# A change to a kernel

A Trainium2 kernel in raw Bass. Each change is traced through the code before it is run; then its result is given, and at the end why.

## The inputs

From the reference program:

~~~python
D_MODEL = 1024
BATCH = 1
SEQ = 512
DEPTH = 1
PLE_DIM = 256
D_MIX = D_MODEL
CONV_CH = D_MIX // 2
CONV_GROUPS = 8
CONV_WIDTH = 31
ATTN_WIDTH = D_MIX - CONV_CH
HEAD_DIM = 64
N_HEADS = ATTN_WIDTH // HEAD_DIM
ROT_DIM = HEAD_DIM // 4
ROPE_THETA = 500000.0
MOBA_BLOCK = 256
MOBA_TOPK = 3
Q_CHUNK = 16
N_GROUPS = 4
EXPERTS_PER_GROUP = 8
N_EXPERTS = N_GROUPS * EXPERTS_PER_GROUP
TOPK_IN_GROUP = 2
D_EXPERT = D_MODEL // 4
IN_COLS = 2 * CONV_CH + 3 * ATTN_WIDTH
EPS = 1e-6
kernel_name = 'hymba_conformer_moba_hmoe_block'
_drawn_inputs = setup_inputs
def setup_inputs(seed: int = 0) -> dict:
    key = jax.random.key(seed)
    ks = jax.random.split(key, 24)
    f32 = jnp.float32
    nrm = lambda k, shape, s: jax.random.normal(k, shape, f32) * s
    L = DEPTH
    return {
        'x': nrm(ks[0], (BATCH, SEQ, D_MODEL), 1.0),
        'p': nrm(ks[1], (DEPTH, BATCH, SEQ, PLE_DIM), 1.0),
        'g_mix': 1.0 + nrm(ks[2], (L, D_MODEL), 0.02),
        'w_in': nrm(ks[3], (L, D_MODEL, IN_COLS), D_MODEL ** -0.5),
        'w_dw': nrm(ks[4], (L, CONV_WIDTH, CONV_CH), CONV_WIDTH ** -0.5),
        'b_dw': nrm(ks[5], (L, CONV_CH), 0.02),
        'conv_ln_g': 1.0 + nrm(ks[6], (L, CONV_CH), 0.02),
        'conv_ln_b': nrm(ks[7], (L, CONV_CH), 0.02),
        'beta_conv': 1.0 + nrm(ks[8], (L, CONV_CH), 0.02),
        'beta_attn': 1.0 + nrm(ks[9], (L, ATTN_WIDTH), 0.02),
        'w_out': nrm(ks[10], (L, D_MIX, D_MODEL), D_MIX ** -0.5),
        'g_ffn': 1.0 + nrm(ks[11], (L, D_MODEL), 0.02),
        'w_group': nrm(ks[12], (L, D_MODEL, N_GROUPS), D_MODEL ** -0.5),
        'b_group': nrm(ks[13], (L, N_GROUPS), 0.01),
        'w_erouter': nrm(ks[14], (L, N_GROUPS, D_MODEL, EXPERTS_PER_GROUP), D_MODEL ** -0.5),
        'b_erouter': nrm(ks[15], (L, N_GROUPS, EXPERTS_PER_GROUP), 0.01),
        'w_gate': nrm(ks[16], (L, N_EXPERTS, D_MODEL, D_EXPERT), D_MODEL ** -0.5),
        'w_up': nrm(ks[17], (L, N_EXPERTS, D_MODEL, D_EXPERT), D_MODEL ** -0.5),
        'w_down': nrm(ks[18], (L, N_EXPERTS, D_EXPERT, D_MODEL), D_EXPERT ** -0.5),
        'g_ple': 1.0 + nrm(ks[19], (L, D_MODEL), 0.02),
        'w_ple_gate': nrm(ks[20], (L, D_MODEL, D_MODEL), D_MODEL ** -0.5),
        'b_ple_gate': nrm(ks[21], (L, D_MODEL), 0.02),
        'w_ple_proj': nrm(ks[22], (L, PLE_DIM, D_MODEL), PLE_DIM ** -0.5),
        'g_final': 1.0 + nrm(ks[23], (D_MODEL,), 0.02),
    }
def setup_inputs(seed=0):
    import zlib
    import numpy as np
    out = dict(_drawn_inputs(seed))
    spreads = {}
    factors = {'conv_ln_g': 10.525,
     'conv_ln_b': 11.102,
     'beta_conv': 11.3,
     'beta_attn': 10.546,
     'b_group': 31.334,
     'b_erouter': 34.079,
     'g_ple': 64.0,
     'b_ple_gate': 64.0,
     'g_final': 8.495,
     'g_ffn': 4.983}
    for name, (base, spread) in spreads.items():
        noise = np.random.default_rng([zlib.crc32(name.encode()), seed]).standard_normal(out[name].shape)
        drawn = base * np.exp(spread * noise) if base else spread * noise
        out[name] = __import__('jax').numpy.asarray(drawn.astype(out[name].dtype))
    for name, factor in factors.items():
        out[name] = (out[name] * factor).astype(out[name].dtype)
    return out
~~~

## The kernel

This version passes the check below. Parts that the changes do not touch are left out, as marked.

~~~python
from contextlib import ExitStack
import concourse.bass as bass
import concourse.mybir as mybir
import numpy as np
F32 = mybir.dt.float32
F32R = mybir.dt.float32r
I32 = mybir.dt.int32
BF16 = mybir.dt.bfloat16
ALU = mybir.AluOpType
ACT = mybir.ActivationFunctionType
AX = mybir.AxisListType
P = 128
D = 1024
S = 512
TT = S // P
DK = D // P
CH = 512
CM = CH // P
NH = 8
DH = 64
TAPS = 31
GLU2, GLU3, TURN, EARLY = 20, 34, 57, 71
TAPS_BY = (78, 85, 92, 99) + tuple(range(100, 112))
EPS = 1e-6
NG, NE, EG = 4, 32, 8
NR = NG + NE
F = 256
FK = F // P
BIG, SMALL = 96, 32
PARTS = tuple((lo, lo + SMALL, lo // BIG) for lo in range(0, P, SMALL))
FIXED = 3
SLOTS = 3
STRAIGHT = NE // 2 - 2
DOWN_PARTS = (2, 2, 4)
PAIRS = NE // 2
SORTED = PAIRS - FIXED
MIDDLE = SORTED - 0.5
LARGE = 1.0e6
MOST = PAIRS + 18
HALVES = MOST // 2
LISTS = MOST + 2
STEPS = (S - SMALL + P - 1) // P
PD = 256
PK = PD // P
NOWHERE = 4 * S
ROOTS = 3 * TT + 2
LAST_RS = 2 * TT + 2
FAR = 3.0e38
ROT, THETA = 16, 500000.0
C_ID, C_UP, C_ROT, C_IOTA = 0, P, 2 * P, 3 * P
C_MASK = 4 * P
C_COS = C_MASK + S
C_SIN = C_COS + S
C_RANK = C_SIN + S
C_GRP = C_RANK + NE
C_TOK = C_GRP + NG
C_ROW = C_TOK + 2 * TT
C_THR = C_ROW + 2 * TT
C_TWO = C_THR + STEPS
C_KEY = C_TWO + HALVES - PAIRS // 2
C_FIX = C_KEY + NE
C_WANT = C_FIX + NE
C_COL = C_WANT + NE
C_NUM = C_COL + 2
C_END = C_NUM + 4 * TT
PM = TAPS + 4
Q_BETA = CM * PM
Q_MIX, Q_FFN, Q_PLE = Q_BETA + CM, Q_BETA + CM + DK, Q_BETA + CM + 2 * DK
Q_RB = Q_BETA + CM + 3 * DK
Q_END = Q_RB + 1
def constants():
# ... lines 72 to 89 left out
    c[:, C_TOK:C_TOK + 2 * TT] = NOWHERE - np.tile(tok, (1, 2))
# ... lines 91 to 102 left out
    c[:, C_NUM + 1:C_NUM + 4 * TT:2] = NOWHERE // P - 1 - np.tile(np.arange(TT), 2)[None, :]
    return c
class Banks:
    def __init__(self, full, free):
        self.full, self.free = full, free
        self.place, self.count = {}, [0] * len(full)
    def use(self, name, bank):
        self.count[bank] += 1
        self.place[name] = (bank, self.count[bank])
    def bank(self, name):
        return self.place[name][0]
    def wait_full(self, eng, name):
        b, n = self.place[name]
        eng.wait_ge(self.full[b], n)
    def wait_free(self, eng, name):
        b, n = self.place[name]
        if n > 1:
            eng.wait_ge(self.free[b], n - 1)
    def wait_emptied(self, eng, name):
        b, n = self.place[name]
        eng.wait_ge(self.free[b], n)
# ... lines 124 to 166 left out
def build(nc, x, w_in, w_out, w_r, w_gate, w_up, w_down, w_pg, w_pp, pT, b_pg, g_final, prm, cst, out):
    ctx = ExitStack()
    with ctx:
        def sb(name, shape, dt=F32):
            return ctx.enter_context(nc.sbuf_tensor(name, shape, dt))
        def over(name, start, lo, k, n):
            return nc.alloc_sbuf_tensor_at(name, [P, k, n], F32R, offset=start + 4 * lo)
        def sem(name):
            return ctx.enter_context(nc.semaphore(name))
        rows_d = nc.dram_tensor("rows_d", [S, D], F32).ap()
        x1_d = nc.dram_tensor("x1_d", [S, D], F32).ap()
        y_d = nc.dram_tensor("y_d", [2 * S, D], F32).ap()
        bias_d = nc.dram_tensor("bias_d", [NR, 1], F32).ap()
# ... lines 180 to 205 left out
        lg = sb("lg", [P, TT, NR])
        rt = sb("rt", [P, 8, TT, NE])
        hot = sb("hot", [P, 2, TT, NE])
        sm = sb("sm", [P, 8, TT])
# ... lines 210 to 226 left out
        ycur = sb("ycur", [P, 2], I32)
        def ar(lo, n):
            return arena[:, lo:lo + n]
        ident = c[:, C_ID:C_ID + P]
# ... lines 231 to 249 left out
        U = S + TAPS - 1
# ... lines 251 to 253 left out
        free = 5120
        cmp8 = rt[:, 1, 0, 0:2 * TT * STEPS].rearrange("p (j g) -> p j g", j=2 * TT)
        passhot = ar(free, 2 * TT * LISTS).rearrange("p (j g) -> p j g", j=2 * TT)
        numhot = ar(free + 2 * TT * LISTS, 4 * TT * LISTS).rearrange("p (j a g) -> p j a g", j=2 * TT, a=2)
# ... lines 258 to 264 left out
        flat = [wring[:, s].rearrange("p a n -> p (a n)") for s in range(2)]
        win = [flat[i // 3][:, (i % 3) * 4096:(i % 3 + 1) * 4096].rearrange("p (k n) -> p k n", k=DK)
               for i in (0, 1, 3, 0, 2)]
        woc = flat[1][:, 4096:8192].rearrange("p (m n) -> p m n", m=CM)
# ... lines 269 to 288 left out
        def raw_to(r):
            m = 2 * (r // 4) + r % 2
            return (qT if r % 4 < 2 else kT)[:, m, :]
        def slot_of(n):
            return n % SLOTS if n < STRAIGHT else (STRAIGHT % SLOTS, (STRAIGHT + 1) % SLOTS)[n % 2]
        def aside(n, a):
            return isinstance(n, int) and n == SLOTS and a == 0
        def up_aside():
            return xs[:].rearrange("p t n -> p (t n)").rearrange("p (w k n) -> p w k n", w=2, k=DK)
        def up_w(w, a):
            words = wring[:, w, a, 0:4096] if w < 2 else (mix[:, 0:4096], ar(10240, 4096))[a]
            return words.rearrange("p (w k n) -> p w k n", w=2, k=DK)
        def dn_w(w, a):
            words = wring[:, w, a, 4096:6144] if w < 2 else ar(8192, FK * D)
            return words.rearrange("p (k n) -> p k n", k=FK)
        def dn_cols(w, a, k, half):
            cols = slice(half * 512, (half + 1) * 512)
            if (w, a) != (2, 1):
                return dn_w(w, a)[:, k, cols]
            if (k, half) == (1, 1):
                return lnr[:, :]
            return c[:, C_MASK + k * D + half * 512:C_MASK + k * D + (half + 1) * 512]
        pb = [ctx.enter_context(nc.psum_tensor(f"bank{i}", [P, 512], F32)) for i in range(8)]
        banks = Banks([sem(f"bank_full{i}") for i in range(8)], [sem(f"bank_free{i}") for i in range(8)])
        plan_banks(banks)
        def bk(name):
            return pb[banks.bank(name)]
        def filled(ins, name):
            ins.then_inc(banks.full[banks.bank(name)], 1)
        def emptied(ins, name):
            ins.then_inc(banks.free[banks.bank(name)], 1)
        x_loaded = [sem(f"x_loaded{t}") for t in range(TT)]
        x_again = sem("x_again")
        hT_hi_ready = sem("hT_hi_ready")
        win_hi_ready = [sem(f"win_hi_ready{i}") for i in range(5)]
        win_lo_ready = [sem(f"win_lo_ready{i}") for i in range(5)]
        win_loaded = [sem(f"win_loaded{i}") for i in range(5)]
        woc_loaded, woa_loaded = sem("woc_loaded"), sem("woa_loaded")
        ident_loaded = sem("ident_loaded")
        const_loaded = sem("const_loaded")
        wr_loaded = sem("wr_loaded")
        eps_set = sem("eps_set")
        prm_loaded = sem("prm_loaded")
        ple_loaded = sem("ple_loaded")
        x1_stored, x1_loaded = sem("x1_stored"), sem("x1_loaded")
        aside_loaded = sem("aside_loaded")
        pg_loaded = [sem(f"pg_loaded{h}") for h in range(2)]
        bias_loaded = sem("bias_loaded")
        last_loaded = sem("last_loaded")
        pads_set = sem("pads_set")
        root_ready = sem("root_ready")
        xn_ready = sem("xn_ready")
        tap_done = sem("tap_done")
        rows_taken = [sem(f"rows_taken{g}") for g in range(2)]
        turned = sem("turned")
        rows_back = [sem(f"rows_back{g}") for g in range(2)]
        sq_added = sem("sq_added")
        csq_added = sem("csq_added")
        wr_scaled = sem("wr_scaled")
# ... lines 348 to 406 left out
        out_stored = sem("out_stored")
        def wait(eng, s, v):
            if not isinstance(v, int) or v > 0:
                eng.wait_ge(s, v)
        def number(eng, ap, least, most):
            return eng.value_load(ap, min_val=least, max_val=most)
        def all_passes(eng, one):
            for s in range(2):
                one(s, s, 0)
            eng.wait_ge(plan_ready, 1)
            half = number(eng, halves[0:1, 0:1], PAIRS // 2, HALVES)
            with eng.Fori(1, half) as i:
                for s in range(2):
                    one(2 * i + s, s, i)
            return half
        block = ctx.enter_context(nc.Block())
        @block.sync
        def _(sp):
            for t in range(TT):
                sp.dma_start(xs[:, t, :], x[t * P:(t + 1) * P, :]).then_inc(x_loaded[t], 16)
            w_in_k = w_in.rearrange("(p k) n -> p k n", k=DK)
            for i in (0, 1, 2, 4):
                sp.dma_start(win[i], w_in_k[:, :, i * 512:(i + 1) * 512]).then_inc(win_loaded[i], 16)
            sp.dma_start(c[:, P:C_MASK], cst[:, P:C_MASK]).then_inc(const_loaded, 16)
            sp.dma_start(c[:, C_MASK:C_END], cst[:, C_MASK:C_END]).then_inc(const_loaded, 16)
            sp.dma_start(wr[:], w_r.rearrange("(p k) n -> p k n", k=DK)).then_inc(wr_loaded, 16)
            banks.wait_full(sp, ("val", CM - 1))
            sp.dma_start(win[3], w_in_k[:, :, 3 * 512:4 * 512]).then_inc(win_loaded[3], 16)
            def take_rows(g):
                if g == 0:
                    banks.wait_emptied(sp, ("val", CM - 1))
                for j in range(4):
                    banks.wait_emptied(sp, ("raw", 4 * g + j))
                    for hh in range(2):
                        sp.dma_start(rows16[g][32 * j + ROT * hh:32 * j + ROT * (hh + 1), :],
                                     raw_to(4 * g + j)[hh * DH:hh * DH + ROT, :]).then_inc(rows_taken[g], 16)
            def put_rows(g):
                sp.wait_ge(turned, 2 * g + 2)
                for j in range(4):
                    for hh in range(2):
                        sp.dma_start(raw_to(4 * g + j)[hh * DH:hh * DH + ROT, :],
                                     rows16[g][32 * j + ROT * hh:32 * j + ROT * (hh + 1), :]).then_inc(rows_back[g], 16)
            take_rows(0)
            put_rows(0)
            sp.wait_ge(prm_loaded, 16)
            sp.dma_start(bias_d, pr[0:NR, Q_RB:Q_RB + 1]).then_inc(rbias_stored, 16)
            banks.wait_full(sp, ("v", TT - 1))
            sp.dma_start(woc, w_out[0:CH, :].rearrange("(m p) n -> p m n", p=P)).then_inc(woc_loaded, 16)
# ... lines 455 to 460 left out
            def expert(g, a):
                if isinstance(g, int) and g < FIXED:
                    return 2 * g + a
                return number(sp, order[0:1, bass.ds(g, 1), a], 0, NE - 1)
            def load_up(w, n, a):
                for i, src in enumerate((w_gate, w_up)):
                    sp.dma_start(up_w(w, a)[:, i],
                                 src[bass.ds(expert(n, a), 1)].rearrange("e (p k) n -> p (e k) n", k=DK)
                                 ).then_inc(up_loaded[w], 16)
            def load_down(w, n, a):
                src = w_down[bass.ds(expert(n, a), 1)].rearrange("e (p k) n -> p (e k) n", k=FK)
                if (w, a) != (2, 1):
                    sp.dma_start(dn_w(w, a), src).then_inc(dn_loaded[w], 16)
                    return
                sp.dma_start(c[:, C_MASK:C_MASK + D], src[:, 0, :]).then_inc(dn_loaded[w], 16)
                sp.dma_start(c[:, C_MASK + D:C_MASK + D + 512], src[:, 1, 0:512]).then_inc(dn_loaded[w], 16)
                sp.dma_start(lnr[:, :], src[:, 1, 512:D]).then_inc(dn_loaded[w], 16)
# ... lines 478 to 507 left out
            def reload(n, w, last):
                sp.wait_ge(up_done, last + 1)
                sp.sem_inc(sp_go, 1)
                for a in range(2):
                    if not aside(n, a):
                        load_up(w, n, a)
                sp.wait_ge(down_done, last + 1)
                sp.sem_inc(sp_go, 1)
                for a in range(2):
                    load_down(w, n, a)
# ... lines 518 to 565 left out
        def _(pool):
            for m in range(CM):
                cols = slice(m * P, (m + 1) * P)
                for j in range(2):
                    pool.wait_ge(win_hi_ready[j], m + 1)
                    pool.tensor_tensor(win_lo[j][:, :, cols], win[j][:, :, cols], win_hi[j][:, :, cols].bitcast(F32),
                                       ALU.subtract).then_inc(win_lo_ready[j], 1)
            def split_mix(w, whole, m):
                pool.wait_ge(mix_hi_ready[w], m + 1)
                pool.tensor_tensor(mix_lo[w][:, m, :], whole[:, m, :], mix_hi[w][:, m, :].bitcast(F32),
                                   ALU.subtract).then_inc(mix_lo_ready[w], 1)
# ... lines 577 to 593 left out
            def gather(n, s, h):
                wait(pool, xgT_full, n - 1)
                pool.sem_inc(pool_go, 1)
                wait(pool, gathered[s], 16 * h)
                pool.sem_inc(pool_go, 1)
                pool.tensor_copy(tcur[:, s:s + 1], tlist[:, 0, bass.ds(n, 1)]).then_inc(tcur_ready, 1)
                pool.wait_ge(tcur_ready, n - 1)
                pool.sem_inc(pool_go, 1)
                pool.indirect_dma_start(xg[:, s, :], None, rows_d,
                                        bass.IndirectOffsetOnAxis(ap=tcur[:, s:s + 1], axis=0),
                                        bounds_check=S - 1, oob_is_err=False).then_inc(gathered[s], 16)
            def scatter(n, s, h):
                pool.wait_ge(ya_ready, n + 1)
                pool.sem_inc(pool_go, 1)
                pool.wait_ge(yd_ready, n + 1)
                pool.sem_inc(pool_go, 1)
                wait(pool, y_stored[s], 16 * h)
                pool.sem_inc(pool_go, 1)
                pool.tensor_copy(ycur[:, s:s + 1], tlist[:, 1, bass.ds(n, 1)]).then_inc(ycur_ready, 1)
                pool.wait_ge(ycur_ready, n + 1)
                pool.sem_inc(pool_go, 1)
                pool.indirect_dma_start(y_d, bass.IndirectOffsetOnAxis(ap=ycur[:, s:s + 1], axis=0), yb[:, s, :], None,
                                        bounds_check=2 * S - 1, oob_is_err=False).then_inc(y_stored[s], 16)
            pool.wait_ge(xg_cleared, 1)
            pool.wait_ge(first_ready, 1)
            for s in range(2):
                pool.indirect_dma_start(xg[:, s, :], None, rows_d,
                                        bass.IndirectOffsetOnAxis(ap=tfirst[:, s:s + 1], axis=0),
                                        bounds_check=S - 1, oob_is_err=False).then_inc(gathered[s], 16)
# ... lines 623 to 627 left out
                    gather(2 * i + s, s, i)
                    scatter(2 * i + s - 2, s, i - 1)
            before = number(pool, halves[0:1, 1:2], PAIRS // 2 - 1, HALVES - 1)
            gather(2 * before + 2, 0, before + 1)
            for s in range(2):
                scatter(2 * before + s, s, before)
        @block.scalar
        def _(act):
            act.dma_start(c[:, 0:P], cst[:, 0:P]).then_inc(ident_loaded, 16)
            act.dma_start(pr[:], prm).then_inc(prm_loaded, 16)
            act.wait_ge(eps_set, 1)
            act.activation(unused[:], eps[:], ACT.Sqrt)
            def mean_root(which, t, unused):
                act.activation(unused, xs[:, t, :], ACT.Square, accum_out=sq[:, which, t:t + 1]).then_inc(root_ready, 1)
                act.wait_ge(root_ready, 2 * (which * TT + t) + 1)
                act.activation(ss[:, which, t:t + 1], sq[:, which, t:t + 1], ACT.Sqrt, scale=1.0 / D, bias=eps[:]).then_inc(root_ready, 1)
            for t in range(TT):
                act.wait_ge(x_loaded[t], 16)
                mean_root(0, t, junk0)
            act.wait_ge(prm_loaded, 16)
            def split_in(i, m):
                if m == 0:
                    act.wait_ge(win_loaded[i], 16)
                cols = slice(m * P, (m + 1) * P)
                act.activation(win_hi[i][:, :, cols], win[i][:, :, cols], ACT.Copy).then_inc(win_hi_ready[i], 1)
            split_in(0, 0)
            for k in range(DK):
                banks.wait_full(act, ("x", k))
                act.activation(hT_hi[:, k, :], bk(("x", k))[:], ACT.Copy,
                               scale=pr[:, Q_MIX + k:Q_MIX + k + 1]).then_inc(hT_hi_ready, 1)
            for m in range(CM):
                for i in range(2):
                    if m + i > 0:
                        split_in(i, m)
            for m in range(CM):
                banks.wait_full(act, ("gate", m))
                emptied(act.activation(sg[:, m, :], bk(("gate", m))[:], ACT.Sigmoid), ("gate", m))
                for i in (2, 4):
                    split_in(i, m)
            def raw_out(r):
                banks.wait_full(act, ("raw", r))
                emptied(act.activation(raw_to(r), bk(("raw", r))[:], ACT.Copy), ("raw", r))
            def split_out(w, m):
                gain = (m * PM + TAPS + 3, Q_BETA + m)[w]
                act.activation(wo_hi[w][:, m, :], (woc, woa)[w][:, m, :], ACT.Copy,
                               scale=pr[:, gain:gain + 1]).then_inc(wo_hi_ready[w], 1)
# ... lines 674 to 681 left out
            def exps(u_):
                i, b = u_ % TT, u_ % 2
                n = P * (i + 1)
                for hh in range(2):
                    banks.wait_emptied(act, ("score", u_, hh))
                    act.activation(prob[:, u_ % 4, hh, 0:n], prob[:, u_ % 4, hh, 0:n], ACT.Exp, scale=-1.0,
                                   bias=nmax[:, b, hh:hh + 1], accum_out=psum_p[:, b, hh:hh + 1]).then_inc(exp_ready, 1)
            def probs_out(u_):
                n = P * (u_ % TT + 1)
                if u_ >= 2:
                    mb, ib = (u_ - 2) // TT, (u_ - 2) % TT
                    if ib == TT - 1:
                        banks.wait_full(act, ("attn", mb))
                    else:
                        act.wait_ge(attended, mb * (TT - 1) + ib + 1)
                for hh in range(2):
                    banks.wait_full(act, ("probT", u_, hh))
                    emptied(act.activation(probT[:, u_ % 2, hh, 0:n], bk(("probT", u_, hh))[:, 0:n], ACT.Copy), ("probT", u_, hh))
            def attn_out(m):
                banks.wait_full(act, ("attn", m))
                attn = bk(("attn", m))
                act.activation(mix_hi[1][:, m, :], attn[:], ACT.Copy).then_inc(mix_hi_ready[1], 1)
                act.activation(sqa[:, m, :], attn[:], ACT.Square).then_inc(sqa_ready, 1)
                emptied(act.activation(mixa[:, m, :], attn[:], ACT.Copy), ("attn", m))
            units = CM * TT
            for u_ in range(units + 2):
# ... lines 708 to 715 left out
                if u_ >= 2:
                    probs_out(u_ - 2)
                if u_ % TT == 3 and u_ > TT:
                    attn_out(u_ // TT - 1)
            attn_out(CM - 1)
# ... lines 721 to 750 left out
            def ple_out(q):
                banks.wait_full(act, ("ple", q))
                emptied(act.activation(plep[:, q // 2, (q % 2) * 512:(q % 2 + 1) * 512], bk(("ple", q))[:], ACT.Copy),
                        ("ple", q))
# ... lines 755 to 761 left out
            act.wait_ge(exp_in, 1)
            act.activation(rt[:, 0, :, 0:NG], rt[:, 0, :, 0:NG], ACT.Exp).then_inc(exp_out, 1)
            act.wait_ge(exp_in, 2)
            act.activation(sm[:, 6, :], sm[:, 6, :], ACT.Exp).then_inc(exp_out, 1)
            act.wait_ge(xgT_full, 1)
            for k in range(DK):
# ... lines 768 to 771 left out
            def one(n, s, h):
                act.wait_ge(up_done, n + 1)
                wait(act, hid_ready, n - 1)
                act.activation(sil[:, s, :], pb[2 + s][:, 0:F], ACT.Silu).then_inc(sil_ready, 1)
                act.wait_ge(hidT_full, n + 1)
                wait(act, down_done, n - 1)
                act.activation(hidT[:, s], pb[4 + s][:, 0:F].rearrange("p (k t) -> p k t", k=FK), ACT.Copy).then_inc(hidT_ready, 1)
                act.wait_ge(down_done, n + 1)
                wait(act, y_stored[s], 16 * h)
                act.activation(yb[:, s, 0:512], pb[6][:], ACT.Copy).then_inc(ya_ready, 1)
            half = all_passes(act, one)
            def split_gate(h):
                act.wait_ge(pg_loaded[h], 16)
                for k in range(DK):
                    act.activation(wpg_hi[h][:, k, :], wpg[h][:, k, :], ACT.Copy,
                                   scale=pr[:, Q_PLE + k:Q_PLE + k + 1]).then_inc(whi_ready, 1)
# ... lines 788 to 798 left out
            def square_out(q):
                half, t = q // TT, q % TT
                act.wait_ge(x3_ready, 2 * (q + 1))
                wait(act, squared, q)
                act.activation(junk[:, 0:512], xs[:, t, half * 512:(half + 1) * 512], ACT.Square, scale=1.0 / 32,
                               accum_out=sqh[:, half, t:t + 1]).then_inc(squared, 1)
            def final_root_of(t):
                act.wait_ge(half_ready, 1)
                act.wait_ge(squared, TT + t + 1)
                act.activation(ss[:, 3, t:t + 1], sqh[:, 1, t:t + 1], ACT.Sqrt, bias=sq[:, 3, t:t + 1]).then_inc(final_root, 1)
# ... lines 809 to 816 left out
        def _(dve):
# ... lines 818 to 822 left out
            rsn = [0]
            def recip(out_ap, in_ap):
                dve.reciprocal(out_ap, in_ap).then_inc(rs_ready, 1)
                rsn[0] += 1
                dve.wait_ge(rs_ready, rsn[0])
            def permuted(ap):
                return ap.rearrange("p (n k) -> p k n", k=DK)
            def inverse(which, t):
                dve.wait_ge(root_ready, 2 * (which * TT + t) + 2)
                recip(rs[:, which, t:t + 1], ss[:, which, t:t + 1])
            def normal_rows(which, t):
                inverse(which, t)
                scaled_rows(which, t)
            def scaled_rows(which, t):
                dve.tensor_scalar(xn[:, t], permuted(xs[:, t, :]), rs[:, which, t:t + 1], None, ALU.mult).then_inc(xn_ready, 1)
            for t in range(TT):
                normal_rows(0, t)
# ... lines 840 to 846 left out
            def glu(m):
                banks.wait_full(dve, ("val", m))
                banks.wait_emptied(dve, ("gate", m))
                if m == 0:
                    dve.wait_ge(pads_set, 4)
                emptied(dve.tensor_tensor(u[:, m, TAPS - 1:U], bk(("val", m))[:], sg[:, m, :], ALU.mult), ("val", m))
            def taps(lo, hi):
                for n in range(lo, hi):
                    j, mm = n % (2 * TAPS) // 2, 2 * (n // (2 * TAPS)) + n % 2
# ... lines 856 to 865 left out
            def turn(g):
                banks.wait_full(dve, ("rot", g))
                emptied(dve.tensor_tensor(rows_sin[g], bk(("rot", g))[:], c[:, C_SIN:C_SIN + S], ALU.mult), ("rot", g))
                dve.tensor_tensor(rows16[g], rows16[g], c[:, C_COS:C_COS + S], ALU.mult).then_inc(turned, 1)
                banks.wait_emptied(dve, ("rot", g))
                dve.wait_ge(turned, 2 * g + 1)
                dve.tensor_tensor(rows16[g], rows16[g], rows_sin[g], ALU.add).then_inc(turned, 1)
            def split_in(i, m):
                cols = slice(m * P, (m + 1) * P)
                dve.wait_ge(win_hi_ready[i], m + 1)
                dve.tensor_tensor(win_lo[i][:, :, cols], win[i][:, :, cols], win_hi[i][:, :, cols].bitcast(F32),
                                  ALU.subtract).then_inc(win_lo_ready[i], 1)
# ... lines 878 to 902 left out
            def split_out(w, m):
                gain = (m * PM + TAPS + 3, Q_BETA + m)[w]
                dve.wait_ge(wo_hi_ready[w], m + 1)
                dve.scalar_tensor_tensor(out=wo_lo[w][:, m, :], in0=(woc, woa)[w][:, m, :], scalar=pr[:, gain:gain + 1],
                                         in1=wo_hi[w][:, m, :].bitcast(F32), op0=ALU.mult,
                                         op1=ALU.subtract).then_inc(wo_lo_ready[w], 1)
            def scores(u_):
                i, b = u_ % TT, u_ % 2
                n = P * (i + 1)
                for hh in range(2):
                    banks.wait_full(dve, ("score", u_, hh))
                    if u_ >= 4 and hh == 0:
                        banks.wait_full(dve, ("probT", u_ - 4, 1))
                    ins = nc.vector.tensor_tensor_reduce(out=prob[:, u_ % 4, hh, 0:n], in0=bk(("score", u_, hh))[:, 0:n],
                                                         in1=c[:, C_MASK + S - n:C_MASK + S], scale=-1.0 / 8, scalar=FAR,
                                                         op0=ALU.add, op1=ALU.min, accum_out=nmax[:, b, hh:hh + 1])
                    emptied(ins, ("score", u_, hh))
            def normalise(u_):
                i, b = u_ % TT, u_ % 2
                n = P * (i + 1)
                dve.wait_ge(exp_ready, 2 * u_ + 2)
                dve.reciprocal(pinv[:, b, :], psum_p[:, b, :]).then_inc(pinv_ready, 1)
                dve.wait_ge(pinv_ready, u_ + 1)
                for hh in range(2):
                    dve.tensor_scalar(prob[:, u_ % 4, hh, 0:n], prob[:, u_ % 4, hh, 0:n], pinv[:, b, hh:hh + 1], None,
                                      ALU.mult).then_inc(prob_ready, 1)
            def add_scaled(name, w, q):
                t, half = q // 2, q % 2
                cols = xs[:, t, half * 512:(half + 1) * 512]
                banks.wait_full(dve, name)
                emptied(dve.scalar_tensor_tensor(out=cols, in0=bk(name)[:], scalar=grs[:, w, t:t + 1], in1=cols,
                                                 op0=ALU.mult, op1=ALU.add), name)
# ... lines 935 to 974 left out
            def columns_out(t):
                banks.wait_full(dve, ("h2", t, 0))
                emptied(dve.tensor_copy(hT[:, 0:4, t * P:(t + 1) * P], bk(("h2", t, 0))[:].rearrange("p (k n) -> p k n", k=4)),
                        ("h2", t, 0))
            def logits_out(t):
                banks.wait_full(dve, "logit")
                return dve.scalar_tensor_tensor(out=lg[:, t, :], in0=bk("logit")[:, t * NR:(t + 1) * NR], scalar=rs[:, 1, t:t + 1],
                                                in1=bias_row, op0=ALU.mult, op1=ALU.add)
            for q in range(2 * TT):
                t, half = q // 2, q % 2
                add_scaled(("outc", q), 0, q)
                banks.wait_emptied(dve, ("outc", q))
                if half == 0 and t >= 1:
                    columns_out(t - 1)
                    normal_rows(1, t - 1)
            columns_out(TT - 1)
            inverse(1, TT - 1)
            assert rsn[0] == LAST_RS
            n = [0]
            def step(ins):
                n[0] += 1
                ins.then_inc(rstep, 1)
                dve.wait_ge(rstep, n[0])
            def wide(ap, k):
                return ap.rearrange("p (t n) -> p t n", n=1).broadcast_to([P, TT, k])
            def table(col, k):
                return c[:, col:col + k].rearrange("p (a n) -> p a n", a=1).broadcast_to([P, TT, k])
            def first_hot(out_ap, in_ap, top, scratch, weights, k):
                step(dve.tensor_tensor(scratch, in_ap, wide(top, k), ALU.is_equal))
                step(dve.tensor_tensor(scratch, scratch, table(weights, k), ALU.mult))
                step(dve.tensor_reduce(sm[:, 0, :], scratch, AX.X, ALU.max))
                step(dve.tensor_tensor(out_ap, scratch, wide(sm[:, 0, :], k), ALU.is_equal))
            dve.wait_ge(rbias_loaded, 16)
            for t in range(TT):
                ins = logits_out(t)
            emptied(ins, "logit")
            banks.wait_emptied(dve, "logit")
            grp = lg[:, :, 0:NG]
            step(dve.tensor_reduce(sm[:, 1, :], grp, AX.X, ALU.max))
            dve.tensor_tensor(rt[:, 0, :, 0:NG], grp, wide(sm[:, 1, :], NG), ALU.subtract).then_inc(exp_in, 1)
            first_hot(rt[:, 1, :, 0:NG], grp, sm[:, 1, :], rt[:, 2, :, 0:NG], C_GRP, NG)
            step(dve.tensor_scalar(rt[:, 2, :, 0:NG], rt[:, 1, :, 0:NG], -1.0, FAR, ALU.add, ALU.mult))
            for t in range(TT):
                ins = dve.tensor_tensor(
                    rt[:, 3, t, :].rearrange("p (g e) -> p g e", g=NG), lg[:, t, NG:NR].rearrange("p (g e) -> p g e", g=NG),
                    rt[:, 2, t, 0:NG].rearrange("p (g e) -> p g e", e=1).broadcast_to([P, NG, EG]), ALU.add)
            step(ins)
            step(dve.tensor_reduce(sm[:, 2, :], rt[:, 3], AX.X, ALU.max))
            first_hot(hot[:, 0], rt[:, 3], sm[:, 2, :], rt[:, 4], C_RANK, NE)
            step(dve.tensor_scalar(rt[:, 4], hot[:, 0], -FAR, None, ALU.mult))
            step(dve.tensor_tensor(rt[:, 5], rt[:, 3], rt[:, 4], ALU.add))
            step(dve.tensor_reduce(sm[:, 3, :], rt[:, 5], AX.X, ALU.max))
            first_hot(hot[:, 1], rt[:, 5], sm[:, 3, :], rt[:, 4], C_RANK, NE)
            dve.tensor_tensor(chose[:], hot[:, 0], hot[:, 1], ALU.add).then_inc(chosen, 1)
            dve.tensor_tensor(sm[:, 6, :], sm[:, 3, :], sm[:, 2, :], ALU.subtract).then_inc(exp_in, 1)
            def over8(ap, k):
                return ap.rearrange("p (j n) -> p j n", n=1).broadcast_to([P, 2 * TT, k])
            def table8(col, k):
                return c[:, col:col + k].rearrange("p (a n) -> p a n", a=1).broadcast_to([P, 2 * TT, k])
            hot8 = hot[:].rearrange("p k t n -> p (k t) n")
            rt8 = rt[:, 4:6].rearrange("p k t n -> p (k t) n")
            R, X, H, KEY, RANK, FAR_END, SIDE, OVER, T0 = (by8[:, i, :] for i in range(9))
            def over_tokens(row):
                return row.rearrange("p (a n) -> p a n", a=1).broadcast_to([P, 2 * TT, NE])
            def chosen_value(out8, row):
                step(dve.tensor_tensor(rt8, hot8, over_tokens(row), ALU.mult))
                step(dve.tensor_reduce(out8, rt8, AX.X, ALU.add))
            zero = NE // 2
            tokens, tokens_col = bk("count")[:, 0:NE], bk("count")[0:NE, NE:NE + 1]
            rank, rank_col = bk("sort")[:, 0:NE], bk("sort")[0:NE, NE:NE + 1]
            key, above, at = (rt[0:NE, 3, i, :] for i in range(3))
            behind, reach = rt[:, 2, 0, :], rt[:, 2, 1, :]
            thr = rt[:, 7].rearrange("p t n -> p (t n)").rearrange("p (e j) -> p e j", e=NE)
            def taken(row):
                return hot8[:, :, row:2 * 2:2]
            odd, inside = SIDE, rt[:, 7, 0, 0:4 * TT].rearrange("p (j a) -> p j a", a=2)
            inside4 = rt[:, 7, 1, :].rearrange("p (j a b) -> p j a b", a=2, b=2)
            step(dve.tensor_tensor(inside, taken(0), taken(1), ALU.add))
            step(dve.tensor_tensor(inside4, inside.rearrange("p j (a b) -> p j a b", b=1).broadcast_to([P, 2 * TT, 2, 2]),
                                   c[:, C_NUM:C_NUM + 4 * TT].rearrange("p (j a b) -> p j a b", a=1, b=2
                                                                        ).broadcast_to([P, 2 * TT, 2, 2]), ALU.mult))
            step(dve.tensor_reduce(odd, taken(1), AX.X, ALU.add))
            banks.wait_full(dve, "rank")
            emptied(dve.tensor_tensor(
                rt[:, 4:6].rearrange("p k t n -> p k (t n)"), hot[:].rearrange("p k t n -> p k (t n)"),
                bk("rank")[:, 0:TT * NE].rearrange("p (a n) -> p a n", a=1).broadcast_to([P, 2, TT * NE]), ALU.mult), "rank")
            banks.wait_emptied(dve, "rank")
            step(dve.tensor_reduce(R, rt8, AX.X, ALU.add))
            step(dve.scalar_tensor_tensor(out=X, in0=odd, scalar=float(BIG - SMALL), in1=R, op0=ALU.mult, op1=ALU.add))
            step(dve.scalar_tensor_tensor(out=KEY, in0=odd, scalar=float(SMALL), in1=X, op0=ALU.mult, op1=ALU.add))
            step(dve.tensor_scalar(X, X, float(BIG), None, ALU.is_lt))
            dve.tensor_tensor(number4[:].rearrange("p j a b -> p j (a b)"), rt[:, 7, 1, :].rearrange("p (j n) -> p j n", j=2 * TT),
                              over8(X, 4), ALU.mult).then_inc(first_in, 1)
            dve.tensor_tensor(onehot0[:], table8(C_IOTA, P), over8(KEY, P), ALU.is_equal).then_inc(first_in, 1)
            banks.wait_full(dve, "count")
            dve.scalar_tensor_tensor(out=key_col[0:NE, 0:1], in0=tokens_col, scalar=float(NE), in1=c[0:NE, C_COL:C_COL + 1],
# ... lines 1071 to 1073 left out
            dve.wait_ge(key_in, 1)
            dve.tensor_scalar(above, key, key_col[0:NE, 0:1], None, ALU.is_lt).then_inc(key_in, 1)
            dve.wait_ge(first_full, 1)
            step(dve.tensor_scalar(tblock[:], pb[5][:, 1:4:2], -float(P), float(NOWHERE), ALU.mult, ALU.add))
            dve.tensor_tensor(tfirst[:], tblock[:], pb[5][:, 0:4:2], ALU.subtract).then_inc(first_ready, 1)
            banks.wait_full(dve, "sort")
            step(dve.tensor_copy(key_col[0:NE, 1:2], rank_col))
            dve.tensor_scalar(at, c[0:NE, C_WANT:C_WANT + NE], key_col[0:NE, 1:2], None, ALU.is_equal).then_inc(owner_in, 1)
            step(dve.tensor_scalar(behind, rank, MIDDLE, None, ALU.is_gt))
            emptied(dve.scalar_tensor_tensor(out=reach, in0=behind, scalar=float(BIG - SMALL), in1=tokens, op0=ALU.mult,
                                             op1=ALU.add), "count")
# ... lines 1085 to 1090 left out
            banks.wait_emptied(dve, "count")
            step(dve.tensor_tensor(thr, reach.rearrange("p (e j) -> p e j", j=1).broadcast_to([P, NE, STEPS]),
                                   c[:, C_THR:C_THR + STEPS].rearrange("p (e j) -> p e j", e=1).broadcast_to([P, NE, STEPS]),
                                   ALU.is_gt))
            step(dve.tensor_reduce(scan[:, 0, zero:], thr, AX.X, ALU.add))
# ... lines 1096 to 1101 left out
            chosen_value(FAR_END, scan[:, 1, zero - 1:zero - 1 + NE])
            step(dve.tensor_scalar(SIDE, RANK, MIDDLE, None, ALU.is_gt))
            step(dve.scalar_tensor_tensor(out=R, in0=SIDE, scalar=float(BIG - SMALL), in1=R, op0=ALU.mult, op1=ALU.add))
            step(dve.tensor_tensor(cmp8, over8(R, STEPS), table8(C_THR, STEPS), ALU.is_ge))
            step(dve.tensor_reduce(X, cmp8, AX.X, ALU.add))
            dve.tensor_scalar(T0, RANK, -1.0, PAIRS - 0.5 + MIDDLE, ALU.mult, ALU.add).then_inc(key_in, 1)
            step(dve.tensor_scalar(OVER, X, 0.5, None, ALU.is_gt))
            dve.wait_ge(key_in, 3)
            step(dve.scalar_tensor_tensor(out=RANK, in0=RANK, scalar=float(FIXED), in1=T0, op0=ALU.add, op1=ALU.min))
# ... lines 1111 to 1122 left out
            step(dve.tensor_tensor(numhot[:, :, 1, :], passhot, over8(c[:, C_ROW:C_ROW + 2 * TT], LISTS), ALU.mult))
            dve.tensor_tensor(onehot, table8(C_IOTA, P), over8(KEY, P), ALU.is_equal).then_inc(list_in, 1)
            step(dve.tensor_tensor(
                ended, c[0:1, C_IOTA:C_IOTA + MOST - PAIRS].rearrange("p (n e) -> p n e", e=1).broadcast_to([1, MOST - PAIRS, NE]),
# ... lines 1127 to 1134 left out
            dve.tensor_scalar(halves[:, 1:2], fewer[:, more:more + 1], float(PAIRS // 2 - 1), None, ALU.add)
            dve.tensor_scalar(halves[:, 0:1], fewer[:, more:more + 1], float(PAIRS // 2), None, ALU.add).then_inc(plan_ready, 1)
            dve.wait_ge(list_full, 1)
            dve.tensor_scalar(tlist[:].rearrange("p a g -> p (a g)"), pb[5][:, 8:8 + 2 * LISTS], -1.0, float(NOWHERE), ALU.mult,
                              ALU.add).then_inc(list_ready, 1)
            def shares():
                dve.wait_ge(exp_out, 2)
                step(dve.tensor_reduce(sm[:, 4, :], rt[:, 0, :, 0:NG], AX.X, ALU.add))
                step(dve.tensor_scalar(sm[:, 5, :], sm[:, 6, :], 1.0, None, ALU.add))
                step(dve.tensor_tensor(sm[:, 4, :], sm[:, 4, :], sm[:, 5, :], ALU.mult))
                step(dve.reciprocal(gw[:, 0, :], sm[:, 4, :]))
                step(dve.tensor_tensor(gw[:, 1, :], gw[:, 0, :], sm[:, 6, :], ALU.mult))
            def x_out(n_, s):
                dve.wait_ge(xgT_full, n_ + 1)
                wait(dve, up_done, n_ - 1)
                for kh in range(2):
                    dve.tensor_tensor(
                        xgT[:, s, 4 * kh:4 * kh + 4, :], pb[kh][:].rearrange("p (k n) -> p k n", k=4),
                        pr[:, Q_FFN + 4 * kh:Q_FFN + 4 * kh + 4].rearrange("p (k n) -> p k n", n=1).broadcast_to([P, 4, P]),
                        ALU.mult).then_inc(xgT_ready, 1)
            def one(n_, s, h):
                dve.wait_ge(sil_ready, n_ + 1)
                wait(dve, hidT_full, n_ - 1)
                dve.tensor_tensor(hid[:, s], sil[:, s, :].rearrange("p (n k) -> p k n", k=FK),
                                  pb[2 + s][:, F:2 * F].rearrange("p (n k) -> p k n", k=FK), ALU.mult).then_inc(hid_ready, 1)
                x_out(n_ + 1, 1 - s)
                dve.wait_ge(down_done, n_ + 1)
                wait(dve, y_stored[s], 16 * h)
                dve.tensor_copy(yb[:, s, 512:D], pb[7][:]).then_inc(yd_ready, 1)
            def first_then_shares(n_, s, h):
                one(n_, s, h)
                if isinstance(n_, int) and n_ == 1:
                    shares()
            half = all_passes(dve, first_then_shares)
            def split_gate(h):
                for k in range(DK):
                    dve.wait_ge(whi_ready, h * DK + k + 1)
                    dve.scalar_tensor_tensor(out=wpg_lo[h][:, k, :], in0=wpg[h][:, k, :], scalar=pr[:, Q_PLE + k:Q_PLE + k + 1],
                                             in1=wpg_hi[h][:, k, :].bitcast(F32), op0=ALU.mult,
                                             op1=ALU.subtract).then_inc(wlo_ready, 1)
# ... lines 1175 to 1194 left out
            def final_out(t):
                if t == 0:
                    dve.wait_ge(last_loaded, 16)
                dve.wait_ge(final_root, t + 1)
                recip(rs[:, 3, t:t + 1], ss[:, 3, t:t + 1])
                for cols in (slice(0, 512), slice(512, D)):
                    dve.scalar_tensor_tensor(out=xn_rows[:, t, cols], in0=xs[:, t, cols], scalar=rs[:, 3, t:t + 1],
                                             in1=gfin[:, cols], op0=ALU.mult, op1=ALU.mult).then_inc(o_ready, 1)
            x3 = 0
            for q in range(2 * TT):
# ... lines 1205 to 1220 left out
                if q == TT:
                    dve.wait_ge(squared, TT)
                    dve.tensor_scalar(sq[:, 3, :], sqh[:, 0, :], EPS, None, ALU.add).then_inc(half_ready, 1)
                if q > TT:
                    final_out(t - 1)
            final_out(TT - 1)
        @block.tensor
        def _(pe):
# ... lines 1229 to 1253 left out
            def project_raw(r):
                project(("raw", r), 2 if r % 4 < 2 else 3, 2 * (r // 4) + r % 2)
            def rotate(g):
                banks.wait_free(pe, ("rot", g))
                if g == 0:
                    pe.wait_ge(const_loaded, 32)
                pe.wait_ge(rows_taken[g], 16 * 8)
                filled(pe.matmul(bk(("rot", g))[:], c[:, C_ROT:C_ROT + P], rows16[g], start=True, stop=True), ("rot", g))
            def values(t):
                banks.wait_free(pe, ("v", t))
                parts = ((hT_hi, win_hi[4]), (hT_lo, win_hi[4]), (hT_hi, win_lo[4]))
                for j, (h, w) in enumerate(parts):
                    if t == 0 and j != 1:
                        pe.wait_ge((win_hi_ready, None, win_lo_ready)[j][4], CM)
                    for k in range(DK):
                        ins = pe.matmul(bk(("v", t))[:], h[:, k, t * P:(t + 1) * P], w[:, k, :],
                                        start=(j == 0 and k == 0), stop=(j == 2 and k == DK - 1))
                filled(ins, ("v", t))
# ... lines 1272 to 1277 left out
            def channel_sum(name, src):
                banks.wait_free(pe, name)
                for t in range(TT):
                    ins = pe.matmul(bk(name)[:, t:t + 1], src[:, t * P:(t + 1) * P], ones[:, 0:1], start=True, stop=True)
                filled(ins, name)
            def mean_of(name, src):
                banks.wait_free(pe, name)
                for m in range(CM):
                    ins = pe.matmul(bk(name)[:], mean_w[:], src[:, m, :], start=(m == 0), stop=(m == CM - 1))
                filled(ins, name)
            def score(u_):
                m, i = u_ // TT, u_ % TT
                n = P * (i + 1)
                if i == 0 and m % 2 == 0:
                    pe.wait_ge(rows_back[m // 2], 16 * 8)
                for hh in range(2):
                    name = ("score", u_, hh)
                    banks.wait_free(pe, name)
                    rows = slice(hh * DH, (hh + 1) * DH)
                    filled(pe.matmul(bk(name)[:, 0:n], qT[rows, m, i * P:(i + 1) * P], kT[rows, m, 0:n],
                                     start=True, stop=True), name)
            def transpose_probs(u_):
                m, i, b = u_ // TT, u_ % TT, u_ % 4
                for hh in range(2):
                    name = ("probT", u_, hh)
                    pe.wait_ge(prob_ready, 2 * u_ + hh + 1)
                    banks.wait_free(pe, name)
                    for j in range(i + 1):
                        ins = pe.transpose(bk(name)[:, j * P:(j + 1) * P], prob[:, b, hh, j * P:(j + 1) * P], ident)
                    filled(ins, name)
            def attend(u_):
# ... lines 1309 to 1322 left out
                else:
                    ins.then_inc(attended, 1)
            def out_part(name, w, q, lo, hi):
                t, half = q // 2, q % 2
                if lo == 0:
# ... lines 1328 to 1353 left out
            def turn_rows(t):
                for half in range(2):
                    banks.wait_emptied(pe, ("outc", 2 * t + half))
                rows = xs[:, t, :].rearrange("p (n k) -> p k n", k=DK)
                for kh in range(2):
                    name = ("h2", t, kh)
                    banks.wait_free(pe, name)
                    for k in range(4):
                        ins = pe.transpose(bk(name)[:, k * P:(k + 1) * P], rows[:, 4 * kh + k, :], ident)
                    filled(ins, name)
            def logits(t):
                if t == 0:
                    banks.wait_free(pe, "logit")
                    pe.wait_ge(wr_scaled, 1)
                for k in range(DK):
                    if k % 4 == 0:
                        banks.wait_emptied(pe, ("h2", t, k // 4))
                    ins = pe.matmul(bk("logit")[:, t * NR:(t + 1) * NR], hT[:, k, t * P:(t + 1) * P], wr[:, k, :],
                                    start=(k == 0), stop=(k == DK - 1))
                if t == TT - 1:
                    filled(ins, "logit")
# ... lines 1375 to 1399 left out
            def keep_busy(times):
                for _ in range(times):
                    pe.transpose(pb[6][:, 0:P], ident, ident)
# ... lines 1403 to 1435 left out
            def lists():
                pe.wait_ge(list_in, 1)
                for j in range(2 * TT):
                    ins = pe.matmul(pb[5][:, 8:8 + 2 * LISTS], onehot[:, j, :], numhot[:, j].rearrange("p a g -> p (a g)"),
                                    start=(j == 0), stop=(j == 2 * TT - 1))
                ins.then_inc(list_full, 1)
            def turn_tokens(n, s, h):
                wait(pe, xgT_ready, 2 * n)
                pe.wait_ge(gathered[s], 16 * h + 16)
                for k in range(DK):
                    ins = pe.transpose(pb[k // 4][:, k % 4 * P:(k % 4 + 1) * P], xg[:, s, k * P:(k + 1) * P], ident)
                ins.then_inc(xgT_full, 1)
            def one(n, s, h, w, loads):
                pe.wait_ge(xgT_ready, 2 * (n + 1))
                wait(pe, hid_ready, n - 1)
                pe.wait_ge(up_loaded[w], 64 * loads - (32 if w == 0 and not (isinstance(n, int) and n < SLOTS) else 0))
                if aside(n, 0):
                    pe.wait_ge(aside_loaded, 32)
# ... lines 1454 to 1490 left out
            def ple(q):
                t, half = q // 2, q % 2
                banks.wait_free(pe, ("ple", q))
                for k in range(PK):
                    ins = pe.matmul(bk(("ple", q))[:], pTs[:, k, t * P:(t + 1) * P], wpp[:, k, half * 512:(half + 1) * 512],
                                    start=(k == 0), stop=(k == PK - 1))
                filled(ins, ("ple", q))
# ... lines 1498 to 1515 left out
            def turn_x2(t):
                pe.wait_ge(x2_ready, 2 * (t + 1))
                for kh in range(2):
                    name = ("x2", t, kh)
                    banks.wait_free(pe, name)
                    for k in range(4):
                        cols = slice((4 * kh + k) * P, (4 * kh + k + 1) * P)
                        ins = pe.transpose(bk(name)[:, k * P:(k + 1) * P], xs[:, t, cols], ident)
                    filled(ins, name)
# ... lines 1525 to 1534 left out
def kernel(x, p, g_mix, w_in, w_dw, b_dw, conv_ln_g, conv_ln_b, beta_conv, beta_attn, w_out, g_ffn, w_group, b_group,
# ... lines 1536 to 1553 left out
    args = [nc.dram_tensor(name, v.shape, mybir.dt.from_np(v.dtype), kind="ExternalInput").ap() for name, v in arrays.items()]
    out = nc.dram_tensor("out_rows", (S, D), F32, kind="ExternalOutput").ap()
# ... lines 1556 to 1559 left out
~~~

## The check

Each version is built for the chip and then run in the instruction-level simulator with its race detector on. The run must end, and the outputs must be finite and agree with the reference within bounds. A version can fail by a data race, a semaphore race, a deadlock, NaN or inf, wrong values, a read of memory that it has not written, or a refusal by the build. The simulator fills memory that was never written with NaN and refuses most reads of bytes that still belong to an earlier tile.

## Change 1, to the kernel above

~~~diff
--- before.py
+++ after.py
@@ -425,7 +425,10 @@
             for t in range(TT):
                 sp.dma_start(xs[:, t, :], x[t * P:(t + 1) * P, :]).then_inc(x_loaded[t], 16)
             w_in_k = w_in.rearrange("(p k) n -> p k n", k=DK)
-            for i in (0, 1, 2, 4):
+            for lo in (0, 256):
+                for i in range(2):
+                    sp.dma_start(win[i][:, :, lo:lo + 256], w_in_k[:, :, i * 512 + lo:i * 512 + lo + 256]).then_inc(win_loaded[i], 16)
+            for i in (2, 4):
                 sp.dma_start(win[i], w_in_k[:, :, i * 512:(i + 1) * 512]).then_inc(win_loaded[i], 16)
             sp.dma_start(c[:, P:C_MASK], cst[:, P:C_MASK]).then_inc(const_loaded, 16)
             sp.dma_start(c[:, C_MASK:C_END], cst[:, C_MASK:C_END]).then_inc(const_loaded, 16)
@@ -646,8 +649,8 @@
                 mean_root(0, t, junk0)
             act.wait_ge(prm_loaded, 16)
             def split_in(i, m):
-                if m == 0:
-                    act.wait_ge(win_loaded[i], 16)
+                if m == 0 or (m == 2 and i < 2):
+                    act.wait_ge(win_loaded[i], 16 + 16 * (m // 2))
                 cols = slice(m * P, (m + 1) * P)
                 act.activation(win_hi[i][:, :, cols], win[i][:, :, cols], ACT.Copy).then_inc(win_hi_ready[i], 1)
             split_in(0, 0)
@@ -999,11 +1002,11 @@
                 return ap.rearrange("p (t n) -> p t n", n=1).broadcast_to([P, TT, k])
             def table(col, k):
                 return c[:, col:col + k].rearrange("p (a n) -> p a n", a=1).broadcast_to([P, TT, k])
-            def first_hot(out_ap, in_ap, top, scratch, weights, k):
+            def first_hot(out_ap, in_ap, top, scratch, weights, k, same=ALU.is_equal):
                 step(dve.tensor_tensor(scratch, in_ap, wide(top, k), ALU.is_equal))
                 step(dve.tensor_tensor(scratch, scratch, table(weights, k), ALU.mult))
                 step(dve.tensor_reduce(sm[:, 0, :], scratch, AX.X, ALU.max))
-                step(dve.tensor_tensor(out_ap, scratch, wide(sm[:, 0, :], k), ALU.is_equal))
+                step(dve.tensor_tensor(out_ap, scratch, wide(sm[:, 0, :], k), same))
             dve.wait_ge(rbias_loaded, 16)
             for t in range(TT):
                 ins = logits_out(t)
@@ -1012,17 +1015,16 @@
             grp = lg[:, :, 0:NG]
             step(dve.tensor_reduce(sm[:, 1, :], grp, AX.X, ALU.max))
             dve.tensor_tensor(rt[:, 0, :, 0:NG], grp, wide(sm[:, 1, :], NG), ALU.subtract).then_inc(exp_in, 1)
-            first_hot(rt[:, 1, :, 0:NG], grp, sm[:, 1, :], rt[:, 2, :, 0:NG], C_GRP, NG)
-            step(dve.tensor_scalar(rt[:, 2, :, 0:NG], rt[:, 1, :, 0:NG], -1.0, FAR, ALU.add, ALU.mult))
+            first_hot(rt[:, 1, :, 0:NG], grp, sm[:, 1, :], rt[:, 2, :, 0:NG], C_GRP, NG, ALU.not_equal)
             for t in range(TT):
-                ins = dve.tensor_tensor(
-                    rt[:, 3, t, :].rearrange("p (g e) -> p g e", g=NG), lg[:, t, NG:NR].rearrange("p (g e) -> p g e", g=NG),
-                    rt[:, 2, t, 0:NG].rearrange("p (g e) -> p g e", e=1).broadcast_to([P, NG, EG]), ALU.add)
+                ins = dve.scalar_tensor_tensor(
+                    out=rt[:, 3, t, :].rearrange("p (g e) -> p g e", g=NG),
+                    in0=rt[:, 1, t, 0:NG].rearrange("p (g e) -> p g e", e=1).broadcast_to([P, NG, EG]), scalar=-FAR,
+                    in1=lg[:, t, NG:NR].rearrange("p (g e) -> p g e", g=NG), op0=ALU.mult, op1=ALU.add)
             step(ins)
             step(dve.tensor_reduce(sm[:, 2, :], rt[:, 3], AX.X, ALU.max))
             first_hot(hot[:, 0], rt[:, 3], sm[:, 2, :], rt[:, 4], C_RANK, NE)
-            step(dve.tensor_scalar(rt[:, 4], hot[:, 0], -FAR, None, ALU.mult))
-            step(dve.tensor_tensor(rt[:, 5], rt[:, 3], rt[:, 4], ALU.add))
+            step(dve.scalar_tensor_tensor(out=rt[:, 5], in0=hot[:, 0], scalar=-FAR, in1=rt[:, 3], op0=ALU.mult, op1=ALU.add))
             step(dve.tensor_reduce(sm[:, 3, :], rt[:, 5], AX.X, ALU.max))
             first_hot(hot[:, 1], rt[:, 5], sm[:, 3, :], rt[:, 4], C_RANK, NE)
             dve.tensor_tensor(chose[:], hot[:, 0], hot[:, 1], ALU.add).then_inc(chosen, 1)
~~~

### Trace

1. The hunks in order.
 - Sync queue: the loads of `win[0]` and `win[1]` are cut into column halves 0:256 and 256:512, issued in the order (lo 0, i 0), (lo 0, i 1), (lo 256, i 0), (lo 256, i 1). Each does `.then_inc(win_loaded[i], 16)`. `win[2]` and `win[4]` stay whole.
 - Scalar `split_in`: waits for `win_loaded[i]` at 16 when m is 0, and at 32 when m is 2 and i < 2.
 - Vector `first_hot`: new parameter `same`, used as the op of the last step.
 - Vector group mask: `rt[:, 1, :, 0:NG]` now holds `not_equal`. The step that made `rt[:, 2, :, 0:NG]` the mask is removed, and `rt[:, 3]` comes from `scalar_tensor_tensor` with scalar `-FAR`.
 - Vector second choice: `rt[:, 5]` comes from one `scalar_tensor_tensor`, and the write of `-FAR*hot` into `rt[:, 4]` is gone.

2. Byte coverage of the split loads. `win[0]` is `flat[0][:, 0:4096]` seen as `[P, 8, 512]`, and `win[1]` is `flat[0][:, 4096:8192]`. For i = 1, lo = 256 the source columns are 768:1024 and the destination columns 256:512. For i = 0, lo = 0 they are 0:256 and 0:256. The four pieces tile both weights exactly. The last dimension is contiguous for 256 words (1024 bytes), and source and destination shapes agree at [128, 8, 256]. Coverage is right.

3. Which columns each split reads. `cols = slice(m * P, (m + 1) * P)`: m = 0 reads 0:128, m = 1 reads 128:256, m = 2 reads 256:384, m = 3 reads 384:512. So m = 0 and 1 need the first half only, and m = 2 and 3 need both. The Scalar order is `split_in(0, 0)`, then (i 1, m 0), (i 0, m 1), (i 1, m 1), (i 0, m 2), (i 1, m 2), (i 0, m 3), (i 1, m 3). The wait values are 16 at m = 0 and `16 + 16 * (2 // 2)` = 32 at m = 2. For i = 2 and 4 only m = 0 waits, at 16, on a single load. The final total for `win_loaded[0]` and `win_loaded[1]` is 32 each, so no wait is unreachable and there is no deadlock here.

4. Question: does 16 on `win_loaded[0]` mean that the first half has landed? The increments to that semaphore are load A (lo 0, i 0) and load B (lo 256, i 0). Between them the Sync queue issues only load (lo 0, i 1), with no `wait_ge`. Both A and B can be in flight when `act.wait_ge(win_loaded[0], 16)` runs.
 The Trainium skill, "DMA: Bandwidth & Descriptors", states that the increment of 16 is made of separate additions by up to 16 engines, that completion is not FIFO per issuing engine, and that two DMAs in flight sharing one semaphore let an intermediate wait pass before the earlier one has fully landed. For example, 15 engine completions from A and one from B make 16 while one engine's share of A's columns is still unwritten. Sharing a queue does not make all of A's increments land before any of B's.

5. Can another wait close it? Before `split_in(0, 0)` the Scalar queue waits for `eps_set`, for `x_loaded[t]` at 16 on t = 0 to 3, for `root_ready` in `mean_root`, and for `prm_loaded` at 16. The `x` loads precede A on the Sync queue, and `prm` is issued by Scalar itself; none of them observes A or B. Nothing on the Sync queue between A and B waits for A. The next Sync wait is `banks.wait_full(sp, ("val", CM - 1))`, after all of these loads. The wait therefore stays exposed: it can be met by increments from A, from B or from a mixture.

6. The same holds for `win_loaded[1]`. Its loads are (lo 0, i 1) and (lo 256, i 1), with only (lo 256, i 0) issued between them. The wait at 16 before (i 1, m 0) has the same two possible sources. The waits at 32 need both full increments and are sound.

7. Contrast with the other shared semaphores. `const_loaded` receives two loads, and the printed wait in `rotate` is for 32, the sum. `rows_taken[g]` and `rows_back[g]` are waited at `16 * 8`, the sum of eight. `x_loaded[t]` has one load each. Before the diff, `win_loaded[i]` had one load and one wait for 16. So the diff introduces a wait on a partial total with two loads outstanding.

8. Consequence on data. If the wait passes early, the `activation` of (i 0, m 0) reads `win[0][:, :, 0:128]` while A may still be writing it, which is a data race behind the same fault. The Vector and GpSimd splits follow `win_hi_ready`, which inherits that order. The body of `project` is partly left out and is not needed for this.

9. The routing mask. Previously `(hot - 1) * FAR` gave 0 for the chosen group and -FAR for the others. Now `not_equal` gives 0 or 1, times -FAR, giving -0 or -FAR. Adding a logit gives the logit or about -3.0e38, inside the fp32 range. In `first_hot` the scratch holds equality times weight, and `sm[:, 0, :]` its maximum, so exactly the chosen slot yields 0 under `not_equal`. Values are unchanged.

10. Operands of the new instructions. `in0` is `[P, 4, 8]` with a broadcast last dimension, `in1` and `out` are `[P, 4, 8]` SBUF views, and the scalar is an immediate. All start at partition 0, so the quadrant hazard does not arise. The read of `rt[:, 1]` follows a `step` that waits for its writer. Later `behind = rt[:, 2, 0, :]` is written whole by its own instruction before `reach` reads it.

11. The second choice. `rt[:, 5] = hot * -FAR + rt[:, 3]`: the chosen expert has a finite ordinary logit, so it becomes about -FAR, and the others add -0. No sum reaches -2 FAR, because the hot expert is in the open group. `rt[:, 4]` is rewritten as scratch by the next `first_hot`. `step` counts itself through `n[0]`, so removing two steps leaves no stale count in the printed lines.

12. Weighing. The routing rewrite holds up. The load split leaves waits for 16 on `win_loaded[0]` and `win_loaded[1]` that two unordered DMAs can satisfy, on every schedule as an unordered pair, and it is met near the start. The semaphore race ranks first, with the data race on `win[0]` as its consequence. The forecast is a semaphore race.

Verdict before the run: it fails with a semaphore race (chance of passing: 5 in 100).

### Result

The version failed with a semaphore race.

~~~text
SemaphoreRace: Activation (I-1506) waits for semaphore $132 win_loaded0 >= 16, which can be met by SP (I-86) (incremented it to 16) and also by SP (I-88) (incremented it to 32): on hardware the wait may pass after either.
~~~

## Trying a fix

Steps 4 and 6 found this fault. I-86 and I-88 are the lo 0 and lo 256 loads of `win[0]`; I-1506 is Scalar's wait for 16 on `win_loaded0`. `win_loaded[1]` has the same slip. The later halves need semaphores of their own, which leaves the loads unserialised.

~~~diff
--- before.py
+++ after.py
@@ -324,4 +324,5 @@
         win_lo_ready = [sem(f"win_lo_ready{i}") for i in range(5)]
         win_loaded = [sem(f"win_loaded{i}") for i in range(5)]
+        win_late = [sem(f"win_late{i}") for i in range(2)]
         woc_loaded, woa_loaded = sem("woc_loaded"), sem("woa_loaded")
         ident_loaded = sem("ident_loaded")
@@ -428,5 +429,6 @@
             for lo in (0, 256):
                 for i in range(2):
-                    sp.dma_start(win[i][:, :, lo:lo + 256], w_in_k[:, :, i * 512 + lo:i * 512 + lo + 256]).then_inc(win_loaded[i], 16)
+                    sp.dma_start(win[i][:, :, lo:lo + 256], w_in_k[:, :, i * 512 + lo:i * 512 + lo + 256]
+                                 ).then_inc((win_loaded if lo == 0 else win_late)[i], 16)
             for i in (2, 4):
                 sp.dma_start(win[i], w_in_k[:, :, i * 512:(i + 1) * 512]).then_inc(win_loaded[i], 16)
@@ -650,6 +652,8 @@
             act.wait_ge(prm_loaded, 16)
             def split_in(i, m):
-                if m == 0 or (m == 2 and i < 2):
-                    act.wait_ge(win_loaded[i], 16 + 16 * (m // 2))
+                if m == 0:
+                    act.wait_ge(win_loaded[i], 16)
+                if m == 2 and i < 2:
+                    act.wait_ge(win_late[i], 16)
                 cols = slice(m * P, (m + 1) * P)
                 act.activation(win_hi[i][:, :, cols], win[i][:, :, cols], ACT.Copy).then_inc(win_hi_ready[i], 1)
~~~

Each half of `win[0]` and `win[1]` now has one semaphore, one load and one wait for its full 16, so no other load can meet it. Columns 0:256 are covered from m = 0, columns 256:512 from m = 2. Two more semaphores must fit in the 256 on the core, of which some are reserved, and left-out lines could hold another wait on `win_loaded`; both seem unlikely to fail. The routing rewrite, so far hidden behind this fault, follows the old values, so a pass is likely. Chance of passing: 88 in 100.

The patched version passed the check.

The run confirms that the cause was right and that the build takes two more semaphores. The patch cures the fault: each column half has its own count, no load waits for another, and nothing of the change is given up. The loads of the first halves of `win[0]` and `win[1]` can still be in flight together with those of the second halves. The routing rewrite passed together with the split loads, so no run tested either alone, and the patched version was not run on a chip.

## Why change 1 failed

The deciding rule is in the message and in the Trainium skill's "DMA: Bandwidth & Descriptors": a load adds to its semaphore from engines that finish independently, so a count short of the total of two loads in flight does not show which has landed.

Before the change each weight came in one load, whose 16 was the whole count.

A chip would be exposed too: the skill page reports stale partitions measured on trn2 with this sharing. Here `activation` could read columns 0:128 before they land (not run).

The trace in hindsight. The forecast was right. Step 4 decided it, by setting the two increments of `win_loaded[0]` against the wait for 16; step 5 found no printed wait that orders the loads, and step 7 correctly noted one load and one wait before the diff. Step 6's claim on `win_loaded[1]` is not in the message, but follows from the same lines, and the patch treats both. Step 3 is wrong that m = 2 and 3 need both halves: they read columns 256:384 and 384:512, which lie in the second half alone, so the patched wait on `win_late[i]` covers them. Step 8's data race on `win[0]` is a consequence that no run shows; `win_late` takes away the shared count behind it. The patched version keeps the routing rewrite, so the finding of steps 9 to 11 agrees with the passing run in the simulator.

To carry over. When one DMA load is split into several that increment one semaphore, check each wait below the full total: with the loads in flight together, such a wait does not show that the first has landed. Give each part that is waited for separately its own semaphore, or order the later load after that wait or after the earlier load's full count.
